# A change to a kernel

A Trainium2 kernel in raw Bass. Each change is traced through the code before it is run; then its result is given, and at the end why.

## The inputs

From the reference program:

~~~python
D_MODEL = 1024
BATCH = 1
SEQ = 512
DEPTH = 1
MIX_WIDTH = D_MODEL
SB_WIDTH = D_MODEL // 2
SB_HEADS = 8
SB_HEAD_DIM = SB_WIDTH // SB_HEADS
POOL_WIDTH = MIX_WIDTH - SB_WIDTH
POOL_WINDOWS = (2, 4, 8, 16)
POOL_GROUPS = len(POOL_WINDOWS)
POOL_GROUP_DIM = POOL_WIDTH // POOL_GROUPS
IN_WIDTH = 3 * SB_WIDTH + POOL_WIDTH
D_FF = -(-8 * D_MODEL // (3 * 256)) * 256
Q_BLOCK = 128
N_MOD = 6
EPS = 1e-6
CHUNK = 64
SSD_EXPAND = 2
SSD_INNER = SSD_EXPAND * D_MODEL
SSD_HEAD_DIM = 64
SSD_HEADS = SSD_INNER // SSD_HEAD_DIM
SSD_GROUPS = 4
SSD_HPG = SSD_HEADS // SSD_GROUPS
SSD_STATE = 128
SSD_CONV = 4
SSD_XBC = SSD_INNER + 2 * SSD_GROUPS * SSD_STATE
SCONV_DIM = D_MODEL
SCONV_K = 3
FFN_HIDDEN = ((8 * D_MODEL + 767) // 768) * 256
IN_SIZES = (SSD_INNER, SSD_XBC, SSD_HEADS, SCONV_DIM, SCONV_DIM, SCONV_DIM, D_MODEL, D_MODEL)
IN_DIM = sum(IN_SIZES)
IN_SPLITS = tuple(int(v) for v in np.cumsum(IN_SIZES)[:-1])
_drawn_inputs = setup_inputs
def setup_inputs(seed=0):
    out = dict(first_inputs(seed))
    for name, value in second_inputs(seed + 1).items():
        if name != "x":
            out[name + "_2"] = value
    return out
def setup_inputs(seed=0):
    import zlib
    import numpy as np
    out = dict(_drawn_inputs(seed))
    spreads = {}
    factors = {'b_cond': 2.863, 'ssd_conv_b_2': 8.0, 'ssd_norm_w_2': 2.842, 'norm_ffn_w_2': 2.799}
    for name, (base, spread) in spreads.items():
        noise = np.random.default_rng([zlib.crc32(name.encode()), seed]).standard_normal(out[name].shape)
        drawn = base * np.exp(spread * noise) if base else spread * noise
        out[name] = __import__('jax').numpy.asarray(drawn.astype(out[name].dtype))
    for name, factor in factors.items():
        out[name] = (out[name] * factor).astype(out[name].dtype)
    return out
~~~

## The kernel

This version passes the check below. Parts that the changes do not touch are left out, as marked.

~~~python
from contextlib import ExitStack
import concourse.bass as bass
from concourse import mybir
F32 = mybir.dt.float32
F32R = mybir.dt.float32r
ALU = mybir.AluOpType
ACT = mybir.ActivationFunctionType
P = 128
T = 512
D = 1024
KT = D // P
FT = 2816 // P
NCH = T // P
EPS = 1e-6
RING = 4
R0 = 4
LEAD = 3
HEADS = 8
KEYS = [(0, 0), (1, 512), (3, 896), (2, 1024)]
KCOL = dict(KEYS)
NZ = 1280
PARTS = [(T, NZ - T, [(1, 512), (3, 896), (2, 1024)]), (0, T, [(0, 0)])]
GROUPS = 4
DOWN_K = [(0, 6), (6, 6), (12, 5), (17, 5)]
U_IN, U_OUT, U_GU1, U_DN1 = 0, 16, 24, 68
U_SC, U_SCP, U_BC, U_SSD, U_MRG, U_WO = 100, 124, 140, 148, 180, 204
U_GU2, U_DN2, U_END = 212, 256, 288
_VECS = [("c", 8), ("b_cond", 48), ("g_mix_pre", 8), ("g_mix_post", 8), ("g_ffn_pre", 8), ("g_ffn_post", 8),
         ("pool_scale", 4), ("norm_mix_w_2", 8), ("conv_w", 96), ("conv_b", 24), ("ssd_norm_w_2", 16),
         ("sconv_w", 24), ("norm_ffn_w_2", 8), ("final_norm_w_2", 8), ("d_skip", 16), ("dt_bias", 32),
         ("a_log", 32), ("eps", 1)]
V, NV = {}, 0
# ... lines 33 to 35 left out
_CONS = [("ones", 128), ("after", 128), ("upto", 128), ("ident", 128), ("inv", 64)]
NSEL = 12 * P
C, NC = {}, 0
# ... lines 39 to 41 left out
def hybrid_blocks(nc, w8, w22, wcond, wdt, wpool, vecs, cons, atts, sels, xin, out):
    ctx = ExitStack()
    def sb(name, shape, dt=F32, stack=ctx):
        return stack.enter_context(nc.sbuf_tensor(name, shape, dt))
    def sem(name):
        return ctx.enter_context(nc.semaphore(name))
    with ctx:
# ... lines 49 to 54 left out
        raw = sb("raw", [P, RING, 1024])
        whi = sb("whi", [P, RING, 1024], F32R)
        wlo = sb("wlo", [P, RING, 1024], F32R)
        rr = sb("rr", [P, T])
        sq = sb("sq", [P, 2, T])
        ssum = sb("ssum", [P, T])
        cvec = sb("cvec", [P, KT])
        mod = sb("mod", [P, 48])
        amix = sb("amix", [P, KT])
        gmix = sb("gmix", [P, KT])
        affn = sb("affn", [P, KT])
# ... lines 66 to 68 left out
        def region(build):
            with ExitStack() as s:
                return build(lambda name, shape, dt=F32, stack=s: sb(name, shape, dt, stack))
        def phase_a(a):
# ... lines 73 to 78 left out
            t.update(qT=a("qT", [P, 2, T]), kT=a("kT", [P, 2, T]), vT=a("vT", [P, T]), vtok=a("vtok", [P, 2, NCH, P]),
                     az=a("az", [P, NZ]), sp_=a("sp", [P, NZ]), pw=a("pw", [P, NZ]),
                     padA=a("padA", [P, 16 + T]), padB=a("padB", [P, 16 + T]), padC=a("padC", [P, 16 + T]),
                     pooled=a("pooled", [P, T]), wp=a("wp", [P, 4, P]), ht1=a("ht1", [P, 2, T]),
                     pfix=a("pfix", [P, 16]))
            return t.values()
        (mixh, mixl, h1h, h1l, cond, macc, att, late, mix1, qT, kT, vT, vtok, az, sp_, pw, padA, padB, padC, pooled, wp,
         ht1, pfix) = region(phase_a)
        def phase_f(n):
            def build(a):
                fh, fl = a(f"fh{n}", [P, FT, T], F32R), a(f"fl{n}", [P, FT, T], F32R)
                with ExitStack() as s:
                    mix = a(f"mixf{n}", [P, KT, T], F32, s)
                return (fh, fl, mix, a(f"hf{n}h", [P, KT, T], F32R), a(f"hf{n}l", [P, KT, T], F32R),
                        a(f"htf{n}", [P, 2, T]), a(f"sg{n}", [P, 2, T]), a(f"ff{n}", [P, 2, T]))
            return build
        fh1, fl1, mix2, h2h, h2l, ht2, sg1, ff1 = region(phase_f(1))
        fh2, fl2, outT, h4h, h4l, ht4, sg2, ff2 = region(phase_f(2))
        def phase_e(a):
            t = dict(h3h=a("h3h", [P, KT, T], F32R), h3l=a("h3l", [P, KT, T], F32R))
            with ExitStack() as s:
                t.update(ml=a("ml", [P, KT, T], F32R, s))
            t.update(mrg=a("mrg", [P, KT, T]))
            with ExitStack() as s:
                t.update(vh=a("vh", [P, KT, T], F32R, s), vl=a("vl", [P, KT, T], F32R, s), ht3=a("ht3", [P, 2, T], F32, s),
                         cb=a("cb", [P, 2, T], F32, s), pr=a("pr", [P, 2, 2 + T], F32, s), cv=a("cv", [P, 2, T], F32, s),
                         sgb=a("sgb", [P, 2, T], F32, s))
            with ExitStack() as s:
# ... lines 107 to 129 left out
        PR = ctx.enter_context(nc.psum_tensor("PR", [P, 4, T], F32))
        AX = ctx.enter_context(nc.psum_tensor("AX", [P, 4, T], F32))
# ... lines 132 to 135 left out
        hi_ready, lo_ready, unit_used, cond_used = map(sem, ("hi_ready", "lo_ready", "unit_used", "cond_used"))
        cvec_ready, mod_ready, msum_done = map(sem, ("cvec_ready", "mod_ready", "msum_done"))
        sq_ready, sq_used, ss_ready, ln_ready, r_ready = map(sem, ("sq_ready", "sq_used", "ss_ready", "ln_ready", "r_ready"))
        msq_ready, vacc = map(sem, ("msq_ready", "vacc"))
        hs_ready, ht_ready, hh_ready, hl_ready, upd_ready, res_ready = map(
            sem, ("hs_ready", "ht_ready", "hh_ready", "hl_ready", "upd_ready", "res_ready"))
        qkvu_ready, vtr_done, vtok_ready = map(sem, ("qkvu_ready", "vtr_done", "vtok_ready"))
        late_ready, z_done, az_ready, e_ready, l_ready, sp_ready = map(
            sem, ("late_ready", "z_done", "az_ready", "e_ready", "l_ready", "sp_ready"))
# ... lines 145 to 148 left out
        mix_ready, sg_ready, ff_ready, fh_ready, fl_ready = map(
            sem, ("mix_ready", "sg_ready", "ff_ready", "fh_ready", "fl_ready"))
# ... lines 151 to 162 left out
        thz_ready, sz_ready, yv_ready, vsq_ready, yy_ready = map(
            sem, ("thz_ready", "sz_ready", "yv_ready", "vsq_ready", "yy_ready"))
# ... lines 165 to 167 left out
        def con_(name, lo=0, n=P, rows=P):
            return con[0:rows, C[name] + lo:C[name] + lo + n]
        def vec_(name, k):
            return vec[:, bass.ds(k + V[name], 1)]
        def tile(t, k):
            return t[:, bass.ds(k, 1), :].rearrange("p a b -> p (a b)")
        def spread(ap, shape):
            return ap.unsqueeze(len(ap.shape)).broadcast_to(shape)
        @block.sync
        def _(sp):
# ... lines 178 to 236 left out
            sp.wait_ge(s_out, 16 * KT)
        @block.gpsimd
        def _(pool):
            with pool.Fori(0, U_END // RING) as i:
                for j in range(RING):
                    pool.wait_ge(hi_ready, RING * i + (j + 1))
                    pool.tensor_tensor(wlo[:, j, :], raw[:, j, :], whi[:, j, :], ALU.subtract).then_inc(lo_ready, 1)
        @block.tensor
        def _(pe):
            def banks(readers, nb=4):
                n = len(readers)
                def wait(i, j):
                    it, pos = (i, j - nb) if j >= nb else (i - 1, j - nb + n)
                    s, base = readers[pos]
                    each = sum(r[0] is s for r in readers)
                    upto = sum(r[0] is s for r in readers[:pos + 1])
                    if j >= nb:
                        pe.wait_ge(s, i * each + (base + upto))
                    else:
                        pe.wait_ge(s, i * each + (base + upto - each))
                return wait
# ... lines 258 to 269 left out
            def sumsq(first):
                for k in range(KT):
                    pe.wait_ge(sq_ready, first + k + 1)
                    mm = pe.matmul(AX[:, 0, :], con_("ones"), sq[:, k % 2, :], start=k == 0, stop=k == KT - 1)
                    mm.then_inc(sq_used, 1)
            def sum_once(n):
                pe.wait_ge(vacc, n)
                pe.matmul(AX[:, 0, :], con_("ones"), ssum[:, :], start=True, stop=True).then_inc(ss_ready, 1)
# ... lines 278 to 289 left out
            def in_unit(u):
                if u >= 2:
                    pe.wait_ge(qkvu_ready, u - 1)
                unit(u, u % RING, h1h, h1l, 0, KT, PR[:, u % 2, :],
                     each=(lambda k: (hl_ready, k + 1)) if u == 0 else None)
            def v_turn(p):
                pe.wait_ge(qkvu_ready, 4 * p + 3)
                if p >= 1:
# ... lines 298 to 368 left out
                for j in range(4):
                    wait(i, j)
                    unit(4 * i + (U_OUT + j), j, mixh, mixl, 0, KT, PR[:, j, :])
            sum_once(9)
            sumsq(8)
            def feed_forward(n, first_u, first_dn, hh, hl, hl0, fh, fl, down_reader):
                wait = banks([(sg_ready, R0 + FT * (n - 1)), (ff_ready, R0 + FT * (n - 1))] * 2)
                with pe.Fori(0, FT // 2) as i:
                    for j in range(4):
                        wait(i, j)
                        unit(4 * i + (first_u + j), j, hh, hl, 0, KT, PR[:, j, :],
                             each=(lambda k: (hl_ready, hl0 + k + 1)) if j == 0 else None)
                pe.wait_ge(sg_ready, R0 + FT * n - 1)
                pe.wait_ge(ff_ready, R0 + FT * n - 1)
                wait = banks([down_reader] * 2, nb=2)
                with pe.Fori(0, KT // 2) as i:
                    for b in range(2):
                        wait(i, b)
                        for j, (k0, nk) in enumerate(DOWN_K):
                            if b == 0:
                                pe.wait_ge(fl_ready, FT * (n - 1) + k0 + nk)
                            unit(8 * i + (first_dn + 4 * b + j), j, fh, fl, k0, nk, PR[:, b, :],
                                 first=j == 0, last=j == 3)
            pe.wait_ge(mix_ready, R0 + 8)
            feed_forward(1, U_GU1, U_DN1, h2h, h2l, 8, fh1, fl1, (mix_ready, R0 + 8))
            sum_once(18)
            sumsq(16)
            wait = banks([(c_ready, R0), (pr_ready, R0), (cv_ready, R0)] * 4)
            with pe.Fori(0, 2) as i:
                for j in range(12):
                    wait(i, j)
                    unit(12 * i + (U_SC + j), j % 4, h3h, h3l, 0, KT, PR[:, j % 4, :],
                         each=(lambda k: (hl_ready, 17 + k)) if j == 0 else None)
            pe.wait_ge(cv_ready, R0 + 7)
            wait = banks([(sgb_ready, R0), (mrg_ready, R0)] * 2)
            with pe.Fori(0, 4) as i:
# ... lines 405 to 465 left out
                mm.then_inc(y_done, 1)
            wait = banks([(xr_ready, R0 + 8), (sz_ready, R0)] * 4)
            def group_sum(g):
                pe.wait_ge(vacc, 4 * g + 18)
                pe.matmul(AX[:, 1, :], con_("ones"), ssum[:, :], start=True, stop=True).then_inc(ss_ready, 1)
            def group_decays(g):
                pe.wait_ge(grp_ready, 3 * g + 2)
# ... lines 473 to 531 left out
            for m in range(8):
                merge(m // 4, m % 4, last_tile=m == 0)
            pe.wait_ge(ml_ready, KT)
            wait = banks([(res_ready, 16)] * 4)
            with pe.Fori(0, 2) as i:
                for j in range(4):
                    wait(i, j)
                    unit(4 * i + (U_WO + j), j, mh, ml, 0, KT, PR[:, j, :])
            sumsq(24)
            feed_forward(2, U_GU2, U_DN2, h4h, h4l, 24, fh2, fl2, (res_ready, 24))
            sumsq(32)
        @block.scalar
        def _(act):
            def hi(i, per, c):
                j = c % RING
                if not isinstance(i, int) or per * i + c >= RING:
                    act.wait_ge(unit_used, per * i + (c - RING + 1))
                act.wait_ge(raw_in[j], (per // RING * 16) * i + 16 * (c // RING + 1))
                act.activation(whi[:, j, :], raw[:, j, :], ACT.Copy).then_inc(hi_ready, 1)
            def squares(first, res0):
                for k in range(KT):
                    if first + k >= 2:
                        act.wait_ge(sq_used, first + k - 1)
                    if res0 is None:
                        act.wait_ge(s_x, 16)
                    else:
                        act.wait_ge(res_ready, res0 + k + 1)
                    act.activation(sq[:, k % 2, :], x[:, k, :], ACT.Square).then_inc(sq_ready, 1)
            def rms(n, ready, count, width=D, bank=0):
                act.preload_act_table_set("natural_log_exp_and_others")
                act.wait_ge(ready, count)
                act.activation(rr[:, :], AX[:, bank, :], ACT.Ln, bias=vec_("eps", 0), scale=1.0 / width).then_inc(ln_ready, 1)
                act.wait_ge(ln_ready, n)
                act.activation(rr[:, :], rr[:, :], ACT.Exp, scale=-0.5).then_inc(r_ready, 1)
            def split_h(first, ht, hh):
                for k in range(KT):
                    act.wait_ge(ht_ready, first + k + 1)
                    act.activation(hh[:, k, :], ht[:, k % 2, :], ACT.Copy).then_inc(hh_ready, 1)
            for s in (mix_ready, sg_ready, c_ready, sgb_ready, xr_ready, sga_ready):
                act.sem_inc(s, R0)
            act.wait_ge(s_con, 48)
            act.activation(cvec[:, :], vec[:, V["c"]:V["c"] + KT], ACT.Silu).then_inc(cvec_ready, 1)
            squares(0, None)
            act.activation(late[:, :, :], att[:, 0:2, :], ACT.Copy).then_inc(late_ready, 1)
            rms(1, sq_used, 8)
            for u in range(LEAD):
                hi(0, 4, u)
            split_h(0, ht1, h1h)
            def in_result(u):
                p, kind = u // 4, u % 4
                act.wait_ge(unit_used, u + 1)
# ... lines 583 to 645 left out
            def keep(sq_slot, bank, dst):
                act.activation(sq[:, sq_slot, :], bank, ACT.Square).then_inc(msq_ready, 1)
                act.activation(dst, bank, ACT.Copy).then_inc(mix_ready, 1)
            with act.Fori(0, 2) as i:
                for j in range(4):
                    hi(i, 4, U_OUT + j + LEAD)
                    act.wait_ge(unit_used, 4 * i + (U_OUT + j + 1))
                    act.wait_ge(vacc, 4 * i + (j + 1))
                    keep(j % 2, PR[:, j, :], tile(mix1, 4 * i + j))
            rms(2, ss_ready, 1)
            squares(8, 0)
            rms(3, sq_used, 16)
            split_h(8, ht2, h2h)
            def feed_forward(n, first_u, sg, ff, fh):
                with act.Fori(0, FT // 2) as i:
                    for b in range(2):
                        hi(i, 4, first_u + 2 * b + LEAD)
                        act.wait_ge(unit_used, 4 * i + (first_u + 2 * b + 1))
                        act.activation(sg[:, b, :], PR[:, 2 * b, :], ACT.Silu).then_inc(sg_ready, 1)
                        hi(i, 4, first_u + 2 * b + 1 + LEAD)
                        act.wait_ge(ff_ready, 2 * i + (R0 + FT * (n - 1) + b + 1))
                        act.activation(tile(fh, 2 * i + b), ff[:, b, :], ACT.Copy).then_inc(fh_ready, 1)
            feed_forward(1, U_GU1, sg1, ff1, fh1)
            with act.Fori(0, KT // 2) as i:
                for b in range(2):
                    for j in range(4):
                        hi(i, 8, U_DN1 + 4 * b + j + LEAD)
                    act.wait_ge(unit_used, 8 * i + (U_DN1 + 4 * b + 4))
                    act.wait_ge(vacc, 2 * i + (10 + b))
                    keep(b, PR[:, b, :], tile(mix2, 2 * i + b))
            rms(4, ss_ready, 2)
            squares(16, 8)
            rms(5, sq_used, 24)
            split_h(16, ht3, h3h)
            act.wait_ge(hl_ready, 24)
            act.wait_ge(s_wdt, 16)
            act.activation(wdth[:, :, :], wdtr[:, :, :], ACT.Copy).then_inc(dt_a, 1)
            with act.Fori(0, 2) as i:
# ... lines 684 to 717 left out
                    atok_ready, 1)
            def v_square(g, j):
                act.wait_ge(yv_ready, 4 * g + (j + 1))
                act.wait_ge(vacc, 4 * g + (17 + j))
                act.activation(sq[:, j % 2, :], tile(yy, 4 * g + j), ACT.Square).then_inc(vsq_ready, 1)
            def decays(g):
                act.wait_ge(atg_done, g + 1)
# ... lines 725 to 758 left out
            with act.Fori(1, GROUPS) as g:
                ssd_group(g)
            v_square(GROUPS, -1)
            rms(GROUPS + 5, ss_ready, GROUPS + 2, width=4 * 512, bank=1)
            for k in range(16):
                act.wait_ge(yy_ready, 16)
                act.activation(yh[:, k, :], yy[:, k, :], ACT.Copy).then_inc(yh_ready, 1)
            with act.Fori(0, 2) as i:
                for m in range(4):
# ... lines 768 to 771 left out
                            act.activation(sga[:, m % 2, :], PR[:, (2 * m) % 4, :], ACT.Sigmoid).then_inc(sga_ready, 1)
                    act.wait_ge(mrg_ready, 4 * i + (R0 + 9 + m))
                    act.activation(tile(mh, 4 * i + m), tile(mrg, 4 * i + m), ACT.Copy).then_inc(mh_ready, 1)
            with act.Fori(0, 2) as i:
                for j in range(4):
                    hi(i, 4, U_WO + j + LEAD)
            squares(24, 16)
            rms(10, sq_used, 32)
            split_h(24, ht4, h4h)
            feed_forward(2, U_GU2, sg2, ff2, fh2)
            with act.Fori(0, KT - 1) as i:
                for j in range(4):
                    hi(i, 4, U_DN2 + j + LEAD)
            hi(0, 4, U_END - 1)
            squares(32, 24)
            rms(11, sq_used, 40)
        @block.vector
        def _(dve):
            counts = {"upd": 0, "hs": 0, "pool": 0}
            def cols(name, k=0, n=KT):
                return vec[:, V[name] + k:V[name] + k + n]
            def make_h(n_r, first, scale, shift, ht, hh, hl):
                dve.wait_ge(r_ready, n_r)
                def full(k):
                    if first + k >= 2:
                        dve.wait_ge(hl_ready, first + k - 1)
                    ins = dve.scalar_tensor_tensor(ht[:, k % 2, :], x[:, k, :], scale(k), rr[:, :], ALU.mult, ALU.mult)
                    if shift is not None:
                        ins.then_inc(hs_ready, 1)
                        counts["hs"] += 1
                        dve.wait_ge(hs_ready, counts["hs"])
                        ins = dve.tensor_scalar(ht[:, k % 2, :], ht[:, k % 2, :], shift(k), None, ALU.add)
                    ins.then_inc(ht_ready, 1)
                full(0)
                for k in range(KT):
                    if k + 1 < KT:
                        full(k + 1)
                    dve.wait_ge(hh_ready, first + k + 1)
                    dve.wait_ge(ht_ready, first + k + 1)
                    dve.tensor_tensor(hl[:, k, :], ht[:, k % 2, :], hh[:, k, :], ALU.subtract).then_inc(hl_ready, 1)
            def mod_unit(n):
                m, k = n // KT, n % KT
                dve.wait_ge(cond_in[n % RING], 16 * (n // RING + 1))
# ... lines 815 to 880 left out
                    dve.tensor_tensor(mixl[:, p, :], AX[:, 3, :], mixh[:, p, :], ALU.subtract).then_inc(mixl_ready, 1)
            dve.wait_ge(msum_done, 6)
            dve.tensor_tensor(mod[:, 16:48], PR[:, 3, 16:48], cols("b_cond", 16, 32), ALU.add).then_inc(mod_ready, 1)
            def accumulate(i, per, c, slot):
                dve.wait_ge(msq_ready, per * i + (c + 1))
                dve.wait_ge(vacc, per * i + (c + 1 + c // 8))
                dve.tensor_tensor(ssum[:, :], ssum[:, :], sq[:, slot, :], ALU.add).then_inc(vacc, 1)
            def post_norm(n_r, mix, gate):
                dve.wait_ge(r_ready, n_r)
                for k in range(KT):
                    dve.scalar_tensor_tensor(mix[:, k, :], mix[:, k, :], gate[:, k:k + 1], rr[:, :], ALU.mult,
                                             ALU.mult).then_inc(upd_ready, 1)
                    counts["upd"] += 1
                    if k > 0:
                        dve.wait_ge(upd_ready, counts["upd"] - 1)
                        dve.tensor_tensor(x[:, k - 1, :], x[:, k - 1, :], mix[:, k - 1, :], ALU.add).then_inc(res_ready, 1)
                dve.wait_ge(upd_ready, counts["upd"])
                dve.tensor_tensor(x[:, KT - 1, :], x[:, KT - 1, :], mix[:, KT - 1, :], ALU.add).then_inc(res_ready, 1)
            dve.memset(ssum[:, :], 0.0).then_inc(vacc, 1)
            with dve.Fori(0, 2) as i:
                for j in range(4):
                    accumulate(i, 4, j, j % 2)
            dve.wait_ge(mod_ready, 3)
            dve.tensor_tensor(gmix[:, :], mod[:, 16:24], cols("g_mix_post"), ALU.mult).then_inc(mod_ready, 1)
            dve.scalar_tensor_tensor(affn[:, :], mod[:, 32:40], 1.0, cols("g_ffn_pre"), ALU.add, ALU.mult).then_inc(
                mod_ready, 1)
            dve.tensor_tensor(gffn[:, :], mod[:, 40:48], cols("g_ffn_post"), ALU.mult).then_inc(mod_ready, 1)
            dve.wait_ge(mod_ready, 6)
            post_norm(2, mix1, gmix)
            make_h(3, 8, lambda k: affn[:, k:k + 1], lambda k: mod[:, 24 + k:25 + k], ht2, h2h, h2l)
            def feed_forward(n, first_u, sg, ff, fh, fl):
                done = FT * (n - 1)
                with dve.Fori(0, FT // 2) as i:
# ... lines 914 to 921 left out
            dve.memset(ssum[:, :], 0.0).then_inc(vacc, 1)
            with dve.Fori(0, KT // 2) as i:
                for b in range(2):
                    accumulate(i, 2, 8 + b, b)
            post_norm(4, mix2, gffn)
            make_h(5, 16, lambda k: cols("norm_mix_w_2", k, 1), None, ht3, h3h, h3l)
            dve.memset(pr[:, :, 0:2], 0.0).then_inc(pad_zero, 1)
            dve.wait_ge(dt_a, 1)
            dve.tensor_tensor(wdtl[:, :, :], wdtr[:, :, :], wdth[:, :, :], ALU.subtract).then_inc(dt_v, 1)
# ... lines 931 to 1007 left out
            def add_square(g, j):
                dve.wait_ge(vsq_ready, 4 * g + (j + 1))
                if j == 0:
                    dve.tensor_copy(ssum[:, :], sq[:, 0, :]).then_inc(vacc, 1)
                else:
                    dve.wait_ge(vacc, 4 * g + (18 + j))
                    dve.tensor_tensor(ssum[:, :], ssum[:, :], sq[:, j % 2, :], ALU.add).then_inc(vacc, 1)
            def norm_group(g):
                dve.wait_ge(r_ready, g + 5)
                for k in range(-4, 0):
                    dve.scalar_tensor_tensor(tile(yy, 4 * g + k), tile(yy, 4 * g + k), halves[:, bass.ds(4 * g + k, 1)],
                                             rr[:, :], ALU.mult, ALU.mult).then_inc(yy_ready, 1)
# ... lines 1020 to 1082 left out
            gate(GROUPS, -1)
            gated(GROUPS, -1)
            add_square(GROUPS, -1)
            norm_group(GROUPS)
            for k in range(16):
                dve.wait_ge(yh_ready, k + 1)
                dve.tensor_tensor(yl[:, k, :], yy[:, k, :], yh[:, k, :], ALU.subtract).then_inc(yl_ready, 1)
            with dve.Fori(0, 2) as i:
                for m in range(4):
# ... lines 1092 to 1098 left out
                    dve.wait_ge(mh_ready, 4 * i + (m + 1))
                    dve.tensor_tensor(tile(ml, 4 * i + m), tile(mrg, 4 * i + m), tile(mh, 4 * i + m),
                                      ALU.subtract).then_inc(ml_ready, 1)
            with dve.Fori(0, 2) as i:
                for j in range(4):
                    dve.wait_ge(unit_used, 4 * i + (U_WO + j + 1))
                    dve.tensor_tensor(tile(x, 4 * i + j), tile(x, 4 * i + j), PR[:, j, :], ALU.add).then_inc(res_ready, 1)
            make_h(10, 24, lambda k: cols("norm_ffn_w_2", k, 1), None, ht4, h4h, h4l)
            feed_forward(2, U_GU2, sg2, ff2, fh2, fl2)
            with dve.Fori(0, KT // 2) as i:
                for b in range(2):
                    dve.wait_ge(unit_used, 8 * i + (U_DN2 + 4 * b + 4))
                    dve.tensor_tensor(tile(x, 2 * i + b), tile(x, 2 * i + b), PR[:, b, :], ALU.add).then_inc(res_ready, 1)
            dve.wait_ge(r_ready, 11)
            for k in range(KT):
                dve.scalar_tensor_tensor(outT[:, k, :], x[:, k, :], cols("final_norm_w_2", k, 1), rr[:, :], ALU.mult,
                                         ALU.mult).then_inc(out_ready, 1)
def kernel(**inputs):
# ... lines 1117 to 1146 left out
    cols = [column(a["c"]), column(a["b_cond"]), column(a["g_mix_pre"]), column(a["g_mix_post"]), column(a["g_ffn_pre"]),
            column(a["g_ffn_post"]), column(a["pool_scale"]), column(a["norm_mix_w_2"]), column(a["ssd_conv_w_2"]),
            column(a["ssd_conv_b_2"]), column(a["ssd_norm_w_2"]), column(a["sconv_w_2"]), column(a["norm_ffn_w_2"]),
            column(a["final_norm_w_2"]), column(np.repeat(a["d_skip_2"][0], 64)),
            np.repeat(a["dt_bias_2"], P, axis=0), np.repeat(a["a_log_2"], P, axis=0),
            np.full((P, 1), EPS, np.float32)]
# ... lines 1153 to 1167 left out
    args = [nc.dram_tensor(n, v.shape, F32, kind="ExternalInput").ap() for n, v in arrays.items()]
    out = nc.dram_tensor("out", (P, KT, T), F32, kind="ExternalOutput").ap()
# ... lines 1170 to 1173 left out
~~~

## The check

Each version is built for the chip and then run in the instruction-level simulator with its race detector on. The run must end, and the outputs must be finite and agree with the reference within bounds. A version can fail by a data race, a semaphore race, a deadlock, NaN or inf, wrong values, a read of memory that it has not written, or a refusal by the build. The simulator fills memory that was never written with NaN and refuses most reads of bytes that still belong to an earlier tile.

## Change 1, to the kernel above

~~~diff
--- before.py
+++ after.py
@@ -21,10 +21,12 @@
 NZ = 1280
 PARTS = [(T, NZ - T, [(1, 512), (3, 896), (2, 1024)]), (0, T, [(0, 0)])]
 GROUPS = 4
+BY_POOL = (2, 4, 6)
 DOWN_K = [(0, 6), (6, 6), (12, 5), (17, 5)]
 U_IN, U_OUT, U_GU1, U_DN1 = 0, 16, 24, 68
 U_SC, U_SCP, U_BC, U_SSD, U_MRG, U_WO = 100, 124, 140, 148, 180, 204
 U_GU2, U_DN2, U_END = 212, 256, 288
+V_OUT, V_DN1, V_SSD, V_WO, V_DN2 = 1, 10, 18, 35, 44
 _VECS = [("c", 8), ("b_cond", 48), ("g_mix_pre", 8), ("g_mix_post", 8), ("g_ffn_pre", 8), ("g_ffn_post", 8),
          ("pool_scale", 4), ("norm_mix_w_2", 8), ("conv_w", 96), ("conv_b", 24), ("ssd_norm_w_2", 16),
          ("sconv_w", 24), ("norm_ffn_w_2", 8), ("final_norm_w_2", 8), ("d_skip", 16), ("dt_bias", 32),
@@ -79,7 +81,7 @@
             t.update(qT=a("qT", [P, 2, T]), kT=a("kT", [P, 2, T]), vT=a("vT", [P, T]), vtok=a("vtok", [P, 2, NCH, P]),
                      az=a("az", [P, NZ]), sp_=a("sp", [P, NZ]), pw=a("pw", [P, NZ]),
                      padA=a("padA", [P, 16 + T]), padB=a("padB", [P, 16 + T]), padC=a("padC", [P, 16 + T]),
-                     pooled=a("pooled", [P, T]), wp=a("wp", [P, 4, P]), ht1=a("ht1", [P, 2, T]),
+                     pooled=a("pooled", [P, T]), wp=a("wp", [P, 4, P]), ht1=a("ht1", [P, RING, T]),
                      pfix=a("pfix", [P, 16]))
             return t.values()
         (mixh, mixl, h1h, h1l, cond, macc, att, late, mix1, qT, kT, vT, vtok, az, sp_, pw, padA, padB, padC, pooled, wp,
@@ -90,7 +92,7 @@
                 with ExitStack() as s:
                     mix = a(f"mixf{n}", [P, KT, T], F32, s)
                 return (fh, fl, mix, a(f"hf{n}h", [P, KT, T], F32R), a(f"hf{n}l", [P, KT, T], F32R),
-                        a(f"htf{n}", [P, 2, T]), a(f"sg{n}", [P, 2, T]), a(f"ff{n}", [P, 2, T]))
+                        a(f"htf{n}", [P, RING, T]), a(f"sg{n}", [P, 2, T]), a(f"ff{n}", [P, 2, T]))
             return build
         fh1, fl1, mix2, h2h, h2l, ht2, sg1, ff1 = region(phase_f(1))
         fh2, fl2, outT, h4h, h4l, ht4, sg2, ff2 = region(phase_f(2))
@@ -100,7 +102,11 @@
                 t.update(ml=a("ml", [P, KT, T], F32R, s))
             t.update(mrg=a("mrg", [P, KT, T]))
             with ExitStack() as s:
-                t.update(vh=a("vh", [P, KT, T], F32R, s), vl=a("vl", [P, KT, T], F32R, s), ht3=a("ht3", [P, 2, T], F32, s),
+                t.update(vh=a("vh", [P, KT, T], F32R, s), vl=a("vl", [P, KT, T], F32R, s))
+                with ExitStack() as s2:
+                    t.update(ht3=a("ht3", [P, RING, T], F32, s2))
+                a("below_cb", [P, 2, T], F32, s)
+                t.update(
                          cb=a("cb", [P, 2, T], F32, s), pr=a("pr", [P, 2, 2 + T], F32, s), cv=a("cv", [P, 2, T], F32, s),
                          sgb=a("sgb", [P, 2, T], F32, s))
             with ExitStack() as s:
@@ -137,8 +143,8 @@
         cvec_ready, mod_ready, msum_done = map(sem, ("cvec_ready", "mod_ready", "msum_done"))
         sq_ready, sq_used, ss_ready, ln_ready, r_ready = map(sem, ("sq_ready", "sq_used", "ss_ready", "ln_ready", "r_ready"))
         msq_ready, vacc = map(sem, ("msq_ready", "vacc"))
-        hs_ready, ht_ready, hh_ready, hl_ready, upd_ready, res_ready = map(
-            sem, ("hs_ready", "ht_ready", "hh_ready", "hl_ready", "upd_ready", "res_ready"))
+        ht_ready, hs_ready, hh_ready, hl_ready, hl_pool, upd_ready, res_ready, res_pool = map(
+            sem, ("ht_ready", "hs_ready", "hh_ready", "hl_ready", "hl_pool", "upd_ready", "res_ready", "res_pool"))
         qkvu_ready, vtr_done, vtok_ready = map(sem, ("qkvu_ready", "vtr_done", "vtok_ready"))
         late_ready, z_done, az_ready, e_ready, l_ready, sp_ready = map(
             sem, ("late_ready", "z_done", "az_ready", "e_ready", "l_ready", "sp_ready"))
@@ -171,6 +177,12 @@
             return vec[:, bass.ds(k + V[name], 1)]
         def tile(t, k):
             return t[:, bass.ds(k, 1), :].rearrange("p a b -> p (a b)")
+        def shared(by_vector, by_pool, n, k):
+            if k in BY_POOL:
+                return by_pool, len(BY_POOL) * n + BY_POOL.index(k) + 1
+            return by_vector, (KT - len(BY_POOL)) * n + k + 1 - sum(b < k for b in BY_POOL)
+        def lo_part(n, k):
+            return shared(hl_ready, hl_pool, n, k)
         def spread(ap, shape):
             return ap.unsqueeze(len(ap.shape)).broadcast_to(shape)
         @block.sync
@@ -237,10 +249,35 @@
             sp.wait_ge(s_out, 16 * KT)
         @block.gpsimd
         def _(pool):
-            with pool.Fori(0, U_END // RING) as i:
-                for j in range(RING):
-                    pool.wait_ge(hi_ready, RING * i + (j + 1))
-                    pool.tensor_tensor(wlo[:, j, :], raw[:, j, :], whi[:, j, :], ALU.subtract).then_inc(lo_ready, 1)
+            def lo(i, c):
+                j = c % RING
+                pool.wait_ge(hi_ready, RING * i + (c + 1))
+                pool.tensor_tensor(wlo[:, j, :], raw[:, j, :], whi[:, j, :], ALU.subtract).then_inc(lo_ready, 1)
+            def units(first, end):
+                with pool.Fori(0, (end - first) // RING) as i:
+                    for j in range(RING):
+                        lo(i, first + j)
+            def residual(n, mix):
+                for k in BY_POOL:
+                    pool.wait_ge(upd_ready, KT * n + k + 1)
+                    pool.tensor_tensor(x[:, k, :], x[:, k, :], mix[:, k, :], ALU.add).then_inc(res_pool, 1)
+            def lo_parts(n, ht, hh, hl):
+                for k in BY_POOL:
+                    pool.wait_ge(hh_ready, KT * n + k + 1)
+                    pool.tensor_tensor(hl[:, k, :], ht[:, k % RING, :], hh[:, k, :], ALU.subtract).then_inc(hl_pool, 1)
+            for u in range(LEAD):
+                lo(0, u)
+            lo_parts(0, ht1, h1h, h1l)
+            units(LEAD, U_GU1 + LEAD)
+            residual(0, mix1)
+            lo_parts(1, ht2, h2h, h2l)
+            units(U_GU1 + LEAD, U_SC + LEAD)
+            residual(1, mix2)
+            lo_parts(2, ht3, h3h, h3l)
+            units(U_SC + LEAD, U_GU2 + LEAD)
+            lo_parts(3, ht4, h4h, h4l)
+            units(U_GU2 + LEAD, U_END - 1)
+            lo(0, U_END - 1)
         @block.tensor
         def _(pe):
             def banks(readers, nb=4):
@@ -291,7 +328,7 @@
                 if u >= 2:
                     pe.wait_ge(qkvu_ready, u - 1)
                 unit(u, u % RING, h1h, h1l, 0, KT, PR[:, u % 2, :],
-                     each=(lambda k: (hl_ready, k + 1)) if u == 0 else None)
+                     each=(lambda k: lo_part(0, k)) if u == 0 else None)
             def v_turn(p):
                 pe.wait_ge(qkvu_ready, 4 * p + 3)
                 if p >= 1:
@@ -369,15 +406,15 @@
                 for j in range(4):
                     wait(i, j)
                     unit(4 * i + (U_OUT + j), j, mixh, mixl, 0, KT, PR[:, j, :])
-            sum_once(9)
+            sum_once(V_OUT + KT)
             sumsq(8)
-            def feed_forward(n, first_u, first_dn, hh, hl, hl0, fh, fl, down_reader):
+            def feed_forward(n, first_u, first_dn, hh, hl, norm, fh, fl, down_reader):
                 wait = banks([(sg_ready, R0 + FT * (n - 1)), (ff_ready, R0 + FT * (n - 1))] * 2)
                 with pe.Fori(0, FT // 2) as i:
                     for j in range(4):
                         wait(i, j)
                         unit(4 * i + (first_u + j), j, hh, hl, 0, KT, PR[:, j, :],
-                             each=(lambda k: (hl_ready, hl0 + k + 1)) if j == 0 else None)
+                             each=(lambda k: lo_part(norm, k)) if j == 0 else None)
                 pe.wait_ge(sg_ready, R0 + FT * n - 1)
                 pe.wait_ge(ff_ready, R0 + FT * n - 1)
                 wait = banks([down_reader] * 2, nb=2)
@@ -390,15 +427,15 @@
                             unit(8 * i + (first_dn + 4 * b + j), j, fh, fl, k0, nk, PR[:, b, :],
                                  first=j == 0, last=j == 3)
             pe.wait_ge(mix_ready, R0 + 8)
-            feed_forward(1, U_GU1, U_DN1, h2h, h2l, 8, fh1, fl1, (mix_ready, R0 + 8))
-            sum_once(18)
+            feed_forward(1, U_GU1, U_DN1, h2h, h2l, 1, fh1, fl1, (mix_ready, R0 + 8))
+            sum_once(V_DN1 + KT)
             sumsq(16)
             wait = banks([(c_ready, R0), (pr_ready, R0), (cv_ready, R0)] * 4)
             with pe.Fori(0, 2) as i:
                 for j in range(12):
                     wait(i, j)
                     unit(12 * i + (U_SC + j), j % 4, h3h, h3l, 0, KT, PR[:, j % 4, :],
-                         each=(lambda k: (hl_ready, 17 + k)) if j == 0 else None)
+                         each=(lambda k: lo_part(2, k)) if j == 0 else None)
             pe.wait_ge(cv_ready, R0 + 7)
             wait = banks([(sgb_ready, R0), (mrg_ready, R0)] * 2)
             with pe.Fori(0, 4) as i:
@@ -466,7 +503,7 @@
                 mm.then_inc(y_done, 1)
             wait = banks([(xr_ready, R0 + 8), (sz_ready, R0)] * 4)
             def group_sum(g):
-                pe.wait_ge(vacc, 4 * g + 18)
+                pe.wait_ge(vacc, 4 * g + V_SSD)
                 pe.matmul(AX[:, 1, :], con_("ones"), ssum[:, :], start=True, stop=True).then_inc(ss_ready, 1)
             def group_decays(g):
                 pe.wait_ge(grp_ready, 3 * g + 2)
@@ -532,14 +569,14 @@
             for m in range(8):
                 merge(m // 4, m % 4, last_tile=m == 0)
             pe.wait_ge(ml_ready, KT)
-            wait = banks([(res_ready, 16)] * 4)
+            wait = banks([(res_ready, 10)] * 4)
             with pe.Fori(0, 2) as i:
                 for j in range(4):
                     wait(i, j)
                     unit(4 * i + (U_WO + j), j, mh, ml, 0, KT, PR[:, j, :])
-            sumsq(24)
-            feed_forward(2, U_GU2, U_DN2, h4h, h4l, 24, fh2, fl2, (res_ready, 24))
-            sumsq(32)
+            sum_once(V_WO + KT)
+            feed_forward(2, U_GU2, U_DN2, h4h, h4l, 3, fh2, fl2, (res_ready, 18))
+            sum_once(V_DN2 + KT)
         @block.scalar
         def _(act):
             def hi(i, per, c):
@@ -548,14 +585,14 @@
                     act.wait_ge(unit_used, per * i + (c - RING + 1))
                 act.wait_ge(raw_in[j], (per // RING * 16) * i + 16 * (c // RING + 1))
                 act.activation(whi[:, j, :], raw[:, j, :], ACT.Copy).then_inc(hi_ready, 1)
-            def squares(first, res0):
+            def squares(first, ready=None):
                 for k in range(KT):
                     if first + k >= 2:
                         act.wait_ge(sq_used, first + k - 1)
-                    if res0 is None:
+                    if ready is None:
                         act.wait_ge(s_x, 16)
                     else:
-                        act.wait_ge(res_ready, res0 + k + 1)
+                        act.wait_ge(*ready(k))
                     act.activation(sq[:, k % 2, :], x[:, k, :], ACT.Square).then_inc(sq_ready, 1)
             def rms(n, ready, count, width=D, bank=0):
                 act.preload_act_table_set("natural_log_exp_and_others")
@@ -563,20 +600,29 @@
                 act.activation(rr[:, :], AX[:, bank, :], ACT.Ln, bias=vec_("eps", 0), scale=1.0 / width).then_inc(ln_ready, 1)
                 act.wait_ge(ln_ready, n)
                 act.activation(rr[:, :], rr[:, :], ACT.Exp, scale=-0.5).then_inc(r_ready, 1)
-            def split_h(first, ht, hh):
+            def split_h(n, ht, hh, shift=None):
                 for k in range(KT):
-                    act.wait_ge(ht_ready, first + k + 1)
-                    act.activation(hh[:, k, :], ht[:, k % 2, :], ACT.Copy).then_inc(hh_ready, 1)
+                    act.wait_ge(ht_ready, KT * n + k + 1)
+                    if shift is None:
+                        ins = act.activation(hh[:, k, :], ht[:, k % RING, :], ACT.Copy)
+                    elif k in BY_POOL:
+                        act.activation(ht[:, k % RING, :], ht[:, k % RING, :], ACT.Identity, bias=shift(k)).then_inc(
+                            hs_ready, 1)
+                        act.wait_ge(hs_ready, len(BY_POOL) * n + BY_POOL.index(k) + 1)
+                        ins = act.activation(hh[:, k, :], ht[:, k % RING, :], ACT.Copy)
+                    else:
+                        ins = act.activation(hh[:, k, :], ht[:, k % RING, :], ACT.Identity, bias=shift(k))
+                    ins.then_inc(hh_ready, 1)
             for s in (mix_ready, sg_ready, c_ready, sgb_ready, xr_ready, sga_ready):
                 act.sem_inc(s, R0)
             act.wait_ge(s_con, 48)
             act.activation(cvec[:, :], vec[:, V["c"]:V["c"] + KT], ACT.Silu).then_inc(cvec_ready, 1)
-            squares(0, None)
+            squares(0)
             act.activation(late[:, :, :], att[:, 0:2, :], ACT.Copy).then_inc(late_ready, 1)
             rms(1, sq_used, 8)
             for u in range(LEAD):
                 hi(0, 4, u)
-            split_h(0, ht1, h1h)
+            split_h(0, ht1, h1h, lambda k: mod[:, k:k + 1])
             def in_result(u):
                 p, kind = u // 4, u % 4
                 act.wait_ge(unit_used, u + 1)
@@ -650,12 +696,12 @@
                 for j in range(4):
                     hi(i, 4, U_OUT + j + LEAD)
                     act.wait_ge(unit_used, 4 * i + (U_OUT + j + 1))
-                    act.wait_ge(vacc, 4 * i + (j + 1))
+                    act.wait_ge(vacc, 4 * i + (V_OUT + j))
                     keep(j % 2, PR[:, j, :], tile(mix1, 4 * i + j))
             rms(2, ss_ready, 1)
-            squares(8, 0)
+            squares(8, lambda k: shared(res_ready, res_pool, 0, k))
             rms(3, sq_used, 16)
-            split_h(8, ht2, h2h)
+            split_h(1, ht2, h2h, lambda k: mod[:, 24 + k:25 + k])
             def feed_forward(n, first_u, sg, ff, fh):
                 with act.Fori(0, FT // 2) as i:
                     for b in range(2):
@@ -671,13 +717,14 @@
                     for j in range(4):
                         hi(i, 8, U_DN1 + 4 * b + j + LEAD)
                     act.wait_ge(unit_used, 8 * i + (U_DN1 + 4 * b + 4))
-                    act.wait_ge(vacc, 2 * i + (10 + b))
+                    act.wait_ge(vacc, 2 * i + (V_DN1 + b))
                     keep(b, PR[:, b, :], tile(mix2, 2 * i + b))
             rms(4, ss_ready, 2)
-            squares(16, 8)
+            squares(16, lambda k: shared(res_ready, res_pool, 1, k))
             rms(5, sq_used, 24)
-            split_h(16, ht3, h3h)
-            act.wait_ge(hl_ready, 24)
+            split_h(2, ht3, h3h)
+            act.wait_ge(*lo_part(2, 6))
+            act.wait_ge(*lo_part(2, 7))
             act.wait_ge(s_wdt, 16)
             act.activation(wdth[:, :, :], wdtr[:, :, :], ACT.Copy).then_inc(dt_a, 1)
             with act.Fori(0, 2) as i:
@@ -718,7 +765,7 @@
                     atok_ready, 1)
             def v_square(g, j):
                 act.wait_ge(yv_ready, 4 * g + (j + 1))
-                act.wait_ge(vacc, 4 * g + (17 + j))
+                act.wait_ge(vacc, 4 * g + (V_SSD - 1 + j))
                 act.activation(sq[:, j % 2, :], tile(yy, 4 * g + j), ACT.Square).then_inc(vsq_ready, 1)
             def decays(g):
                 act.wait_ge(atg_done, g + 1)
@@ -759,9 +806,10 @@
             with act.Fori(1, GROUPS) as g:
                 ssd_group(g)
             v_square(GROUPS, -1)
-            rms(GROUPS + 5, ss_ready, GROUPS + 2, width=4 * 512, bank=1)
             for k in range(16):
-                act.wait_ge(yy_ready, 16)
+                if k == 5:
+                    rms(GROUPS + 5, ss_ready, GROUPS + 2, width=4 * 512, bank=1)
+                act.wait_ge(yy_ready, k + 1 if k < 12 else 16)
                 act.activation(yh[:, k, :], yy[:, k, :], ACT.Copy).then_inc(yh_ready, 1)
             with act.Fori(0, 2) as i:
                 for m in range(4):
@@ -772,43 +820,54 @@
                             act.activation(sga[:, m % 2, :], PR[:, (2 * m) % 4, :], ACT.Sigmoid).then_inc(sga_ready, 1)
                     act.wait_ge(mrg_ready, 4 * i + (R0 + 9 + m))
                     act.activation(tile(mh, 4 * i + m), tile(mrg, 4 * i + m), ACT.Copy).then_inc(mh_ready, 1)
+            def x_square(i, per, c, v0):
+                act.wait_ge(res_ready, per * i + (c + (10 if v0 == V_WO else 18) + 1))
+                act.wait_ge(vacc, per * i + (v0 + c))
+                act.activation(sq[:, c % 2, :], tile(x, per * i + c), ACT.Square).then_inc(msq_ready, 1)
             with act.Fori(0, 2) as i:
                 for j in range(4):
                     hi(i, 4, U_WO + j + LEAD)
-            squares(24, 16)
-            rms(10, sq_used, 32)
-            split_h(24, ht4, h4h)
+                    x_square(i, 4, j, V_WO)
+            rms(10, ss_ready, 7)
+            split_h(3, ht4, h4h)
             feed_forward(2, U_GU2, sg2, ff2, fh2)
-            with act.Fori(0, KT - 1) as i:
-                for j in range(4):
-                    hi(i, 4, U_DN2 + j + LEAD)
-            hi(0, 4, U_END - 1)
-            squares(32, 24)
-            rms(11, sq_used, 40)
+            def down_tile(i, b):
+                for j in range(4):
+                    c = U_DN2 + 4 * b + j + LEAD
+                    if not isinstance(i, int) or 8 * i + c < U_END:
+                        hi(i, 8, c)
+                x_square(i, 2, b, V_DN2)
+            with act.Fori(0, 3) as i:
+                down_tile(i, 0)
+                down_tile(i, 1)
+            down_tile(3, 0)
+            down_tile(3, 1)
+            rms(11, ss_ready, 8)
         @block.vector
         def _(dve):
-            counts = {"upd": 0, "hs": 0, "pool": 0}
+            counts = {"upd": 0, "pool": 0}
             def cols(name, k=0, n=KT):
                 return vec[:, V[name] + k:V[name] + k + n]
-            def make_h(n_r, first, scale, shift, ht, hh, hl):
+            def make_h(n_r, n, scale, shift, ht, hh, hl):
                 dve.wait_ge(r_ready, n_r)
                 def full(k):
-                    if first + k >= 2:
-                        dve.wait_ge(hl_ready, first + k - 1)
-                    ins = dve.scalar_tensor_tensor(ht[:, k % 2, :], x[:, k, :], scale(k), rr[:, :], ALU.mult, ALU.mult)
-                    if shift is not None:
-                        ins.then_inc(hs_ready, 1)
-                        counts["hs"] += 1
-                        dve.wait_ge(hs_ready, counts["hs"])
-                        ins = dve.tensor_scalar(ht[:, k % 2, :], ht[:, k % 2, :], shift(k), None, ALU.add)
-                    ins.then_inc(ht_ready, 1)
+                    if k >= RING:
+                        dve.wait_ge(*lo_part(n, k - RING))
+                    dve.scalar_tensor_tensor(ht[:, k % RING, :], x[:, k, :], scale(k), rr[:, :], ALU.mult,
+                                             ALU.mult).then_inc(ht_ready, 1)
                 full(0)
                 for k in range(KT):
                     if k + 1 < KT:
                         full(k + 1)
-                    dve.wait_ge(hh_ready, first + k + 1)
-                    dve.wait_ge(ht_ready, first + k + 1)
-                    dve.tensor_tensor(hl[:, k, :], ht[:, k % 2, :], hh[:, k, :], ALU.subtract).then_inc(hl_ready, 1)
+                    if k in BY_POOL:
+                        continue
+                    dve.wait_ge(hh_ready, KT * n + k + 1)
+                    if shift is None:
+                        ins = dve.tensor_tensor(hl[:, k, :], ht[:, k % RING, :], hh[:, k, :], ALU.subtract)
+                    else:
+                        ins = dve.scalar_tensor_tensor(hl[:, k, :], ht[:, k % RING, :], shift(k), hh[:, k, :], ALU.add,
+                                                       ALU.subtract)
+                    ins.then_inc(hl_ready, 1)
             def mod_unit(n):
                 m, k = n // KT, n % KT
                 dve.wait_ge(cond_in[n % RING], 16 * (n // RING + 1))
@@ -881,25 +940,27 @@
                     dve.tensor_tensor(mixl[:, p, :], AX[:, 3, :], mixh[:, p, :], ALU.subtract).then_inc(mixl_ready, 1)
             dve.wait_ge(msum_done, 6)
             dve.tensor_tensor(mod[:, 16:48], PR[:, 3, 16:48], cols("b_cond", 16, 32), ALU.add).then_inc(mod_ready, 1)
-            def accumulate(i, per, c, slot):
-                dve.wait_ge(msq_ready, per * i + (c + 1))
-                dve.wait_ge(vacc, per * i + (c + 1 + c // 8))
+            def accumulate(i, per, c, slot, first, v0):
+                dve.wait_ge(msq_ready, per * i + (first + c + 1))
+                dve.wait_ge(vacc, per * i + (v0 + c))
                 dve.tensor_tensor(ssum[:, :], ssum[:, :], sq[:, slot, :], ALU.add).then_inc(vacc, 1)
             def post_norm(n_r, mix, gate):
                 dve.wait_ge(r_ready, n_r)
+                def residual(k, updates):
+                    if k not in BY_POOL:
+                        dve.wait_ge(upd_ready, updates)
+                        dve.tensor_tensor(x[:, k, :], x[:, k, :], mix[:, k, :], ALU.add).then_inc(res_ready, 1)
                 for k in range(KT):
                     dve.scalar_tensor_tensor(mix[:, k, :], mix[:, k, :], gate[:, k:k + 1], rr[:, :], ALU.mult,
                                              ALU.mult).then_inc(upd_ready, 1)
                     counts["upd"] += 1
                     if k > 0:
-                        dve.wait_ge(upd_ready, counts["upd"] - 1)
-                        dve.tensor_tensor(x[:, k - 1, :], x[:, k - 1, :], mix[:, k - 1, :], ALU.add).then_inc(res_ready, 1)
-                dve.wait_ge(upd_ready, counts["upd"])
-                dve.tensor_tensor(x[:, KT - 1, :], x[:, KT - 1, :], mix[:, KT - 1, :], ALU.add).then_inc(res_ready, 1)
+                        residual(k - 1, counts["upd"] - 1)
+                residual(KT - 1, counts["upd"])
             dve.memset(ssum[:, :], 0.0).then_inc(vacc, 1)
             with dve.Fori(0, 2) as i:
                 for j in range(4):
-                    accumulate(i, 4, j, j % 2)
+                    accumulate(i, 4, j, j % 2, 0, V_OUT)
             dve.wait_ge(mod_ready, 3)
             dve.tensor_tensor(gmix[:, :], mod[:, 16:24], cols("g_mix_post"), ALU.mult).then_inc(mod_ready, 1)
             dve.scalar_tensor_tensor(affn[:, :], mod[:, 32:40], 1.0, cols("g_ffn_pre"), ALU.add, ALU.mult).then_inc(
@@ -907,7 +968,7 @@
             dve.tensor_tensor(gffn[:, :], mod[:, 40:48], cols("g_ffn_post"), ALU.mult).then_inc(mod_ready, 1)
             dve.wait_ge(mod_ready, 6)
             post_norm(2, mix1, gmix)
-            make_h(3, 8, lambda k: affn[:, k:k + 1], lambda k: mod[:, 24 + k:25 + k], ht2, h2h, h2l)
+            make_h(3, 1, lambda k: affn[:, k:k + 1], lambda k: mod[:, 24 + k:25 + k], ht2, h2h, h2l)
             def feed_forward(n, first_u, sg, ff, fh, fl):
                 done = FT * (n - 1)
                 with dve.Fori(0, FT // 2) as i:
@@ -922,9 +983,9 @@
             dve.memset(ssum[:, :], 0.0).then_inc(vacc, 1)
             with dve.Fori(0, KT // 2) as i:
                 for b in range(2):
-                    accumulate(i, 2, 8 + b, b)
+                    accumulate(i, 2, b, b, 8, V_DN1)
             post_norm(4, mix2, gffn)
-            make_h(5, 16, lambda k: cols("norm_mix_w_2", k, 1), None, ht3, h3h, h3l)
+            make_h(5, 2, lambda k: cols("norm_mix_w_2", k, 1), None, ht3, h3h, h3l)
             dve.memset(pr[:, :, 0:2], 0.0).then_inc(pad_zero, 1)
             dve.wait_ge(dt_a, 1)
             dve.tensor_tensor(wdtl[:, :, :], wdtr[:, :, :], wdth[:, :, :], ALU.subtract).then_inc(dt_v, 1)
@@ -1010,7 +1071,7 @@
                 if j == 0:
                     dve.tensor_copy(ssum[:, :], sq[:, 0, :]).then_inc(vacc, 1)
                 else:
-                    dve.wait_ge(vacc, 4 * g + (18 + j))
+                    dve.wait_ge(vacc, 4 * g + (V_SSD + j))
                     dve.tensor_tensor(ssum[:, :], ssum[:, :], sq[:, j % 2, :], ALU.add).then_inc(vacc, 1)
             def norm_group(g):
                 dve.wait_ge(r_ready, g + 5)
@@ -1083,8 +1144,9 @@
             gate(GROUPS, -1)
             gated(GROUPS, -1)
             add_square(GROUPS, -1)
-            norm_group(GROUPS)
             for k in range(16):
+                if k == 4:
+                    norm_group(GROUPS)
                 dve.wait_ge(yh_ready, k + 1)
                 dve.tensor_tensor(yl[:, k, :], yy[:, k, :], yh[:, k, :], ALU.subtract).then_inc(yl_ready, 1)
             with dve.Fori(0, 2) as i:
@@ -1099,16 +1161,20 @@
                     dve.wait_ge(mh_ready, 4 * i + (m + 1))
                     dve.tensor_tensor(tile(ml, 4 * i + m), tile(mrg, 4 * i + m), tile(mh, 4 * i + m),
                                       ALU.subtract).then_inc(ml_ready, 1)
+            dve.memset(ssum[:, :], 0.0).then_inc(vacc, 1)
             with dve.Fori(0, 2) as i:
                 for j in range(4):
                     dve.wait_ge(unit_used, 4 * i + (U_WO + j + 1))
                     dve.tensor_tensor(tile(x, 4 * i + j), tile(x, 4 * i + j), PR[:, j, :], ALU.add).then_inc(res_ready, 1)
-            make_h(10, 24, lambda k: cols("norm_ffn_w_2", k, 1), None, ht4, h4h, h4l)
+                    accumulate(i, 4, j, j % 2, 16, V_WO)
+            make_h(10, 3, lambda k: cols("norm_ffn_w_2", k, 1), None, ht4, h4h, h4l)
             feed_forward(2, U_GU2, sg2, ff2, fh2, fl2)
+            dve.memset(ssum[:, :], 0.0).then_inc(vacc, 1)
             with dve.Fori(0, KT // 2) as i:
                 for b in range(2):
                     dve.wait_ge(unit_used, 8 * i + (U_DN2 + 4 * b + 4))
                     dve.tensor_tensor(tile(x, 2 * i + b), tile(x, 2 * i + b), PR[:, b, :], ALU.add).then_inc(res_ready, 1)
+                    accumulate(i, 2, b, b, 24, V_DN2)
             dve.wait_ge(r_ready, 11)
             for k in range(KT):
                 dve.scalar_tensor_tensor(outT[:, k, :], x[:, k, :], cols("final_norm_w_2", k, 1), rr[:, :], ALU.mult,
~~~

### Trace

1. Hunks, in order.
 - Constants: `BY_POOL = (2, 4, 6)` and the `V_*` bases for `vacc`.
 - `ht1`, `htf{n}`, `ht3` grow from 2 to `RING` slots. `ht3` sits in an inner stack, with `below_cb` allocated after it closes.
 - Semaphores `hl_pool` and `res_pool` are added, with helpers `shared` and `lo_part`.
 - gpsimd: its one loop becomes segments with `residual` and `lo_parts` between them.
 - tensor: `each` lambdas, `vacc` bases, `res_ready` bases; the last two `sumsq` become `sum_once`.
 - scalar: `squares`, `split_h` (now adds the shift), `rms(9)` moved to k == 5, `x_square`, `down_tile`.
 - vector: `make_h`, `accumulate`, `post_norm`, `norm_group(GROUPS)` moved, two new memsets of `ssum`.

2. Does `shared` count correctly? The vector share is k = 0,1,3,5,7. With n=0 the formula gives 1, 2, 4-1=3, 6-2=4, 8-3=5. The Pool share k = 2,4,6 gives 1,2,3. For n=2, k=7 it is 10+5=15, and k=6 is 6+3=9. Each semaphore has one incrementing engine in the printed lines, in that order.

3. Do the Pool segments cover units 0 to 287 once? `lo(0,0..2)`; `units(3, 27)` is 24 units, 6 trips; `units(27, 103)` is 76, 19 trips; `units(103, 215)` is 112, 28 trips; `units(215, 287)` is 72, 18 trips; then 287. Slot `c % RING` for c=3 is 3, for c=4 is 0, and `RING * i + (c + 1)` gives 4 and 5. Coverage is exact.

4. Can Pool block another engine at a segment border? Before `split_h(0)` ACT has issued `hi` for 0..2. Before `rms(2)` the last `hi` is 4+16+3+3=26. Before `rms(4)` it is 24+68+4+3+3=102. Before `rms(10)` it is 4+204+3+3=214. These match the Pool borders 3, 27, 103, 215, so Pool reaches each `residual` or `lo_parts` without needing a `hi` that comes after it.

5. The `ht` ring. `full(k)` for k≥4 waits `lo_part(n, k - RING)`: k=4 on hl 0, k=6 on Pool's hl 2, k=7 on hl 3. Each hl follows `hh_ready`, so ACT's read of the slot is over as well. In `make_h` trip k=5, `full(6)` waits for Pool hl 2; that needs only hh 2, whose ht 2 was issued in trip 1. No cycle.

6. Is the shift applied everywhere? For k outside `BY_POOL`, ACT writes hh = ht+shift and DVE forms `(ht + shift) - hh` with ADD then SUBTRACT. For k in `BY_POOL`, ACT writes ht+shift in place, waits `hs_ready` (1..3 for n=0, 4..6 for n=1), copies to hh, and Pool subtracts from the shifted ht. Both agree, and the Trainium skill gives an ACTIVATE as func(scale*in + bias). The shift for norm 1, `mod[:, 24 + k:25 + k]`, is ordered by `dve.wait_ge(mod_ready, 3)` and 6 before the ht increments. The `mod[:, 0:8]` write and its wait are left out; the DVE read it before its own add earlier.

7. DVE dropped its wait on `ht_ready`. `hh_ready` is incremented by ACT after `ht_ready` at KT*n+k+1, so the order still follows. Norms without a shift take the plain Copy and subtraction.

8. Residual by Pool: `upd_ready` reaches 8 in the first `post_norm` and 16 in the second, matching `KT * n + k + 1`. ACT's squares wait both semaphores for all k; `rms(3)` and `rms(5)` follow, and DVE reads x and writes the new ht only after `r_ready`. Thus Pool's reads of mix1 and mix2 end before their bytes are reused. rr is also safe: the residual at k=7 follows update 8.

9. `ht3` slots 2 and 3 lie on `cb`. Could cb be written while ht3 is live? The writer of cb is left out. ACT waits `lo_part(2, 6)` and `lo_part(2, 7)`, the last users of slots 2 and 3; PE's first `U_SC` unit waits all eight parts as well, so results from those units come later still. `pr` begins 8 KiB past ht3's start and does not touch it, so the early `pr` memset is free. `below_cb` is not in `t`, so the order of the tuple is unchanged.

10. Space: each of phase_a and phase_f grows 4 KiB, while phase_e keeps its end. Totals cannot be formed because allocations are left out.

11. `vacc`: memset 1, eight adds 9, memset 10, 18; four groups of four give 34; memset 35 = V_WO, 43; memset 44 = V_DN2, 52. PE waits 9, 18, 43, 52. `group_sum(4)` waits 34. `ss_ready` runs 1, 2, 3..6, 7, 8, as the `rms` calls ask. `msq_ready` bases are 0, 8, 16, 24.

12. Do the new memsets race with PE reading ssum? The first follows `norm_group(GROUPS)`, which waited `r_ready` 9, after `group_sum(4)`. The second follows `make_h(10)`, which waited `r_ready` 10, after `sum_once(43)`. Closed.

13. `res_ready` now stands at 10 after two post norms, 18 after W_O, 26 at the end. `x_square` waits 11..18, then 19..26. PE banks with base 10: i=0 needs 7..10, i=1 needs 11..14, the reads of the first four tiles. Down with base 18, two per trip: trip 0 needs 17 and 18, trip 1 needs 19 and 20. Correct.

14. Loop progress in W_O: ACT `hi` for unit U_WO+4i+j+3 needs unit_used U_WO+4i+j, then `x_square` j needs unit U_WO+4i+j, whose weights are already split. DVE then adds, and `accumulate` awaits the square. Down: `down_tile(3,0)` covers 283..286, `down_tile(3,1)` only 287 (288 fails the `< U_END` test). `raw_in` for 283: 32*3 + 16*65 = 16*71, and 283//4+1 = 71. `sq` slot reuse is held by vacc.

15. `rms(9)` moved. ACT copies yh 0..4 on `yy_ready` 1..5, all from earlier groups. DVE subtracts k=0..3, then `norm_group(4)` waits `r_ready` 9, which ACT gives at k=5 with no wait on that group. At k=12 ACT waits 16. No cycle. rr overwritten while `norm_group(3)` reads it? `ss_ready` 6 needs vacc 34, produced by DVE's `add_square` behind `norm_group(3)`. Do the earlier yh and yl writes hit bytes still in use? Their placement is left out, but the last `v_square` waits `yv_ready` 16, after the last gated result.

16. Operands: Pool touches only SBUF (x, mix, ht, hh, hl), while PSUM stays with DVE, ACT and PE. The bias is a [P, 1] column. Legal.

17. No fault in the printed lines. The riskiest access is cb on ht3's upper half, closed by `act.wait_ge(*lo_part(2, 6))` with its partner for 7. What remains is left-out layout and any left-out wait with an old count. The forecast is a pass.

Verdict before the run: it passes the check (chance of passing: 86 in 100).

### Result

The version passed the check.

## Why change 1 passed

A near version was refused by the build:

~~~text
ValueError: I-479: Engine Pool is invalid for TensorScalarPtr instruction. Must be DVE. A scalar_tensor_tensor runs only on the Vector engine (DVE), and the compiler refuses the program. Use nc.vector.scalar_tensor_tensor
  line 1236, in kernel: hybrid_blocks(nc, *args, out)
  line 250, in hybrid_blocks: @block.gpsimd
  line 275, in _: lo_parts(0, ht1, h1h, h1l, lambda k: mod[:, k:k + 1])
  line 270, in lo_parts: ins = pool.scalar_tensor_tensor(hl[:, k, :], ht[:, k % RING, :], shift(k), hh[:, k, :],
~~~

From that version to this one (the hunks that bear on the fault; 3 others are left out):

~~~diff
--- before.py
+++ after.py
@@ -144,6 +144,6 @@
         sq_ready, sq_used, ss_ready, ln_ready, r_ready = map(sem, ("sq_ready", "sq_used", "ss_ready", "ln_ready", "r_ready"))
         msq_ready, vacc = map(sem, ("msq_ready", "vacc"))
-        ht_ready, hh_ready, hl_ready, hl_pool, upd_ready, res_ready, res_pool = map(
-            sem, ("ht_ready", "hh_ready", "hl_ready", "hl_pool", "upd_ready", "res_ready", "res_pool"))
+        ht_ready, hs_ready, hh_ready, hl_ready, hl_pool, upd_ready, res_ready, res_pool = map(
+            sem, ("ht_ready", "hs_ready", "hh_ready", "hl_ready", "hl_pool", "upd_ready", "res_ready", "res_pool"))
         qkvu_ready, vtr_done, vtok_ready = map(sem, ("qkvu_ready", "vtr_done", "vtok_ready"))
         late_ready, z_done, az_ready, e_ready, l_ready, sp_ready = map(
@@ -262,19 +262,14 @@
                     pool.wait_ge(upd_ready, KT * n + k + 1)
                     pool.tensor_tensor(x[:, k, :], x[:, k, :], mix[:, k, :], ALU.add).then_inc(res_pool, 1)
-            def lo_parts(n, ht, hh, hl, shift=None):
+            def lo_parts(n, ht, hh, hl):
                 for k in BY_POOL:
                     pool.wait_ge(hh_ready, KT * n + k + 1)
-                    if shift is None:
-                        ins = pool.tensor_tensor(hl[:, k, :], ht[:, k % RING, :], hh[:, k, :], ALU.subtract)
-                    else:
-                        ins = pool.scalar_tensor_tensor(hl[:, k, :], ht[:, k % RING, :], shift(k), hh[:, k, :],
-                                                        ALU.add, ALU.subtract)
-                    ins.then_inc(hl_pool, 1)
+                    pool.tensor_tensor(hl[:, k, :], ht[:, k % RING, :], hh[:, k, :], ALU.subtract).then_inc(hl_pool, 1)
             for u in range(LEAD):
                 lo(0, u)
-            lo_parts(0, ht1, h1h, h1l, lambda k: mod[:, k:k + 1])
+            lo_parts(0, ht1, h1h, h1l)
             units(LEAD, U_GU1 + LEAD)
             residual(0, mix1)
-            lo_parts(1, ht2, h2h, h2l, lambda k: mod[:, 24 + k:25 + k])
+            lo_parts(1, ht2, h2h, h2l)
             units(U_GU1 + LEAD, U_SC + LEAD)
             residual(1, mix2)
@@ -606,8 +601,13 @@
                 act.wait_ge(ln_ready, n)
                 act.activation(rr[:, :], rr[:, :], ACT.Exp, scale=-0.5).then_inc(r_ready, 1)
-            def split_h(first, ht, hh, shift=None):
+            def split_h(n, ht, hh, shift=None):
                 for k in range(KT):
-                    act.wait_ge(ht_ready, first + k + 1)
+                    act.wait_ge(ht_ready, KT * n + k + 1)
                     if shift is None:
+                        ins = act.activation(hh[:, k, :], ht[:, k % RING, :], ACT.Copy)
+                    elif k in BY_POOL:
+                        act.activation(ht[:, k % RING, :], ht[:, k % RING, :], ACT.Identity, bias=shift(k)).then_inc(
+                            hs_ready, 1)
+                        act.wait_ge(hs_ready, len(BY_POOL) * n + BY_POOL.index(k) + 1)
                         ins = act.activation(hh[:, k, :], ht[:, k % RING, :], ACT.Copy)
                     else:
~~~

For the low parts the passing version gives Pool only `pool.tensor_tensor(hl[:, k, :], ht[:, k % RING, :], hh[:, k, :], ALU.subtract)`, a form that the kernel before the change already ran on Pool for `wlo`. The risky tiles are k = 2, 4, 6 in the two norms with a shift: the low part must be (ht + shift) - hh, but Pool may not run `scalar_tensor_tensor`, the fused form of it.

The near version asked Pool for that form, `pool.scalar_tensor_tensor(..., shift(k), ..., ALU.add, ALU.subtract)`. The build refused it at `lo_parts(0, ht1, h1h, h1l, lambda k: mod[:, k:k + 1])`: "Engine Pool is invalid for TensorScalarPtr instruction. Must be DVE". The message supplies this rule.

This version moves the addition to ACT. For `k in BY_POOL`, `split_h` writes ht + shift back into `ht` with `ACT.Identity, bias=shift(k)`, waits for `hs_ready`, and only then copies `ht` to `hh`. Pool waits for `hh_ready`, so it subtracts from the shifted `ht`. The `hs_ready` wait orders the write of `ht` before the copy's read on the same engine; a version without it was not run. The other five tiles keep the fused form on DVE, where the message allows it.

On a chip. No chip run of this version is shown, and a pass in the simulator leaves that open.

The trace in hindsight. The forecast was right. Step 6 carried the value argument: ACT shifts `ht`, waits for `hs_ready` at 1..3 and 4..6, and Pool only subtracts. Step 16 concluded "Legal" from memory spaces and the bias shape; it did not test whether Pool may run the instruction, which is what the near version failed on.

Step 15 is false in "with no wait on that group": `rms(GROUPS + 5, ss_ready, GROUPS + 2, ...)` waits for `ss_ready` 6, the last group's sum, available once `vacc` is 34. There is still no cycle, since that sum needs no `norm_group(GROUPS)`.

Steps 6, 9, 10 and 15 rested partly on left-out lines: the `mod[:, 0:8]` write, the writer of `cb`, the space total and the `yh` placement. The pass settles them for the build and simulator.

To carry over. When work moves from the Vector engine to Pool, check that Pool may run each instruction, as well as its operands' memory. If a fused shift has to be split off, check that the shifted value is written and waited for before the copy and the subtraction read it.
